# A change to a kernel

A Trainium2 kernel in raw Bass. Each change is traced through the code before it is run; then its result is given, and at the end why.

## The inputs

From the reference program:

~~~python
D_MODEL = 1024
BATCH = 1
SEQ = 256
DEPTH = 2
MIX_WIDTH = D_MODEL
ATT_WIDTH = MIX_WIDTH // 2
FOURIER_WIDTH = MIX_WIDTH - ATT_WIDTH
N_HEADS = 8
HEAD_DIM = ATT_WIDTH // (2 * N_HEADS)
V_HEAD_DIM = 2 * HEAD_DIM
N_FGROUPS = 4
FGROUP_DIM = FOURIER_WIDTH // N_FGROUPS
IN_COLS = 3 * ATT_WIDTH + FOURIER_WIDTH
D_FF = ((8 * D_MODEL + 3 * 256 - 1) // (3 * 256)) * 256
Q_BLOCK = 128
LN_EPS = 1e-5
SUBLN_EPS = 1e-5
ALPHA = (2.0 * DEPTH) ** 0.25
BETA = (8.0 * DEPTH) ** -0.25
LAMBDA_STD = 0.1
DEPTH_2 = 1
N_ATTN_HEADS = 8
HEAD_DIM_2 = 64
ATTN_WIDTH = N_ATTN_HEADS * HEAD_DIM_2
N_CONV_GROUPS = 8
CONV_GROUP_DIM = 64
CONV_WIDTH = N_CONV_GROUPS * CONV_GROUP_DIM
CONV_KSIZE = 3
D_FF_2 = 2816
N_SUBLAYERS = 3
N_MOD = 3
EPS = 1e-6
FFN_RES_WEIGHT = 0.5
MIX_IN_WIDTH = 3 * CONV_WIDTH + 3 * ATTN_WIDTH + 2 * D_MODEL
_drawn_inputs = setup_inputs
def setup_inputs(seed=0):
    out = dict(first_inputs(seed))
    for name, value in second_inputs(seed + 1).items():
        if name != "x":
            out[name + "_2"] = value
    return out
def setup_inputs(seed=0):
    import zlib
    import numpy as np
    out = dict(_drawn_inputs(seed))
    spreads = {}
    factors = {'ln_in_g': 4.515,
     'ln_in_b': 3.253,
     'lam_params': 4.548,
     'subln_g': 8.0,
     'b_f': 8.0,
     'ln1_g': 3.511,
     'ln1_b': 3.409,
     'ln2_g': 3.604,
     'ln2_b': 3.498,
     'norm1_g_2': 8.0,
     'norm2_g_2': 7.262,
     'b_merge_2': 8.0,
     'norm3_g_2': 64.0,
     'final_g_2': 7.961,
     'w_attn_out_2': 3.144}
    for name, (base, spread) in spreads.items():
        noise = np.random.default_rng([zlib.crc32(name.encode()), seed]).standard_normal(out[name].shape)
        drawn = base * np.exp(spread * noise) if base else spread * noise
        out[name] = __import__('jax').numpy.asarray(drawn.astype(out[name].dtype))
    for name, factor in factors.items():
        out[name] = (out[name] * factor).astype(out[name].dtype)
    return out
~~~

## The kernel

This version passes the check below. Parts that the changes do not touch are left out, as marked.

~~~python
import math
from contextlib import ExitStack
import numpy as np
import concourse.bass as bass
from concourse import mybir
F32 = mybir.dt.float32
F32R = mybir.dt.float32r
ALU = mybir.AluOpType
ACT = mybir.ActivationFunctionType
AX_X = mybir.AxisListType.X
P = 128
S = 256
D = 1024
KT = D // P
DEPTH = 2
HEADS = 8
ATT = 512
HD = 32
VD = 64
GROUPS = 4
FF = 2816
FT = FF // (2 * P)
# ... lines 23 to 30 left out
MODS = 3 * KT
SHIFT_SCALE = 2 * KT
HALF = 512
# ... lines 34 to 39 left out
LNI_G, LNI_B, C_COL, B_ADA, NORM_G, B_MERGE, CONV_W = 0, 8, 16, 24, 96, 120, 136
COMMON_COLS = CONV_W + 12
IDENT, TRI, ONES, MASK, DFT_S, DFT_C, DIST, Q_SCALE = 0, 128, 256, 384, 768, 1024, 1280, 1792
# ... lines 43 to 48 left out
def fused_blocks(nc, x, stream, ada, w_f, layer_params, common_params, rows, consts32, out):
    with ExitStack() as ctx:
        def sb(name, shape, dt=F32):
            return ctx.enter_context(nc.sbuf_tensor(name, shape, dt))
        def sem(name):
            return ctx.enter_context(nc.semaphore(name))
# ... lines 55 to 61 left out
        x_full = sb("x_full", [P, 4, S])
# ... lines 63 to 72 left out
        cp = sb("cp", [P, COMMON_COLS])
        c_act = sb("c_act", [P, KT])
        mods = sb("mods", [P, 72])
# ... lines 76 to 81 left out
        work = sb("work", [P, WORK])
# ... lines 83 to 88 left out
        gate_act = view(2 * S)
        hidden = view(2 * S)
# ... lines 91 to 108 left out
        lam_prod = view(2 * HD)
        v_at = used[0]
        v_s = view(2 * ATT).rearrange("p (m n) -> p m n", m=2)
        used[0] = v_at
# ... lines 113 to 118 stand in the diff
        gate_b = view(4 * S).rearrange("p (k n) -> p k n", k=4)
        gate_c = view(4 * S).rearrange("p (k n) -> p k n", k=4)
# ... lines 121 to 132 left out
        ident = c32[:, IDENT:IDENT + P]
        tri = c32[:, TRI:TRI + P]
        ones = c32[:, ONES:ONES + P]
# ... lines 136 to 156 left out
        B = [banks[:, i, :] for i in range(8)]
        GATE, UP = banks[:, 0:2, :], banks[:, 2:4, :]
# ... lines 159 to 166 stand in the diff
        chunk_done = sem("chunk_done")
        consts_landed = sem("consts_landed")
# ... lines 169 to 177 left out
        gate_rows_landed = sem("gate_rows_landed")
        final_row_landed = sem("final_row_landed")
# ... lines 180 to 185 stand in the diff
        gates_kept = sem("gates_kept")
        gate_sums_kept = sem("gate_sums_kept")
# ... lines 188 to 192 left out
        summed = sem("summed")
# ... lines 194 to 214 left out
        first_full_ready = sem("first_full_ready")
# ... lines 216 to 220 left out
        gate_ready = sem("gate_ready")
        up_rest_kept = sem("up_rest_kept")
        up_ready = sem("up_ready")
        silu_done = sem("silu_done")
# ... lines 225 to 287 left out
        def back(n):
            return n if n < 2 * DEPTH else n - 1
        def half_of(n, m):
            return 2 * n + m if n not in (4, 5) else 4 + n + 2 * m
# ... lines 292 to 299 stand in the diff
        FFN1_T = DEPTH * LAYER_CHUNKS // SLOTS
        assert LAYER_CHUNKS % SLOTS == 0 and (3 * FT) % SLOTS == 0
# ... lines 302 to 304 left out
        def _(sp):
            for b in range(4):
                sp.dma_start(h[:, b // 2, b % 2 * HALF:(b % 2 + 1) * HALF],
                             x[b // 2 * P:(b // 2 + 1) * P, b % 2 * HALF:(b % 2 + 1) * HALF]).then_inc(x_landed[b], 16)
# ... lines 309 to 323 left out
            for b in range(4):
                sp.wait_ge(out_ready, b + 1)
                sp.dma_start(out[b // 2 * P:(b // 2 + 1) * P, b % 2 * HALF:(b % 2 + 1) * HALF],
                             z[:, b // 2, b % 2 * HALF:(b % 2 + 1) * HALF]).then_inc(stored, 16)
            sp.wait_ge(stored, 64)
        @block.gpsimd
        def _(pool):
# ... lines 331 to 392 left out
            pool.wait_ge(h_ready, 4 * (2 * DEPTH) + 4)
# ... lines 394 to 399 left out
        def _(pe):
# ... lines 401 to 427 left out
            def high_row(n, k):
                if k == 0:
                    pe.wait_ge(first_hi_ready, back(n) + 1)
                elif k < CASTS:
                    pe.wait_ge(x_hi_ready, (CASTS - 1) * back(n) + k)
                else:
                    pe.wait_ge(last_hi_ready, (KT - CASTS) * back(n) + k - CASTS + 1)
            def low_row(n, k):
                pe.wait_ge(x_ready, 8 * back(n) + k + 1)
            def split_projection(t, j, pair):
                pe.wait_ge(lo_ready, 3 * t + (j + 1))
                wh, wl = chunk(w_hi, j % SLOTS, KT), chunk(w_lo, j % SLOTS, KT)
                for k in range(KT):
                    for n in range(2):
                        cols = slice(n * P, (n + 1) * P)
                        nc.tensor.matmul(pair[:, n, :], wh[:, k, cols], x_parts[:, k, :, :].rearrange("p a n -> p (a n)"),
                                         start=k == 0, stop=False, skip_group_check=True)
                        last = nc.tensor.matmul(pair[:, n, 0:S], wl[:, k, cols], x_hi[:, k, :], start=False,
# ... lines 446 to 453 stand in the diff
                    high_row(n_in, k)
                    for part in (wh, wl):
                        for n in range(2):
                            nc.tensor.matmul(pair[:, n, 0:S], part[:, k, n * P:(n + 1) * P], x_hi[:, k, :],
                                             start=k == 0 and part is wh, stop=False, skip_group_check=True)
                    low_row(n_in, k)
                    for n in range(2):
                        last = nc.tensor.matmul(pair[:, n, S:2 * S], wh[:, k, n * P:(n + 1) * P], x_lo[:, k, :],
                                                start=False, stop=k == KT - 1, skip_group_check=True)
                last.then_inc(chunk_done, 1)
            def second_projection(t, j, pair):
                wh, wl = chunk(w_hi, j % SLOTS, KT), chunk(w_lo, j % SLOTS, KT)
                pe.wait_ge(hi_ready, 3 * t + (j + 1))
                for k in range(KT):
                    for n in range(2):
                        nc.tensor.matmul(pair[:, n, :], wh[:, k, n * P:(n + 1) * P],
                                         x_parts[:, k, :, :].rearrange("p a n -> p (a n)"), start=k == 0, stop=False,
                                         skip_group_check=True)
# ... lines 472 to 524 left out
            def last_to_residual(n, t, j, sources, before=lambda k: None, between=lambda: None, spare=None):
# ... lines 526 to 537 left out
                pe.wait_ge(left_added, HALVED.index(n) + 1)
                to_residual(t, j, sources[0], False, banks=(3,), part=right, done=chunk_done)
                to_residual(t, j + 1, sources[1], False, banks=(3,), stop=True, part=right, done=chunk_done)
            def transposes(n):
                for b in range(4) if n in FIRST_Z else (0, 2, 1, 3):
# ... lines 543 to 549 left out
                    for k in range(4 * c, 4 * c + 4):
                        if m == 1 and k in (0, 2, 4):
                            pe.wait_ge(z_ready, made + k // 2 + 1)
                        last = nc.tensor.transpose(XT[k // 2][:, k % 2 * S + m * P:k % 2 * S + (m + 1) * P],
                                                   z[:, m, k * P:(k + 1) * P], ident)
# ... lines 555 to 561 stand in the diff
                pe.wait_ge(hid_ready, step + 1)
                to_residual(t, j, (hid_hi, hid_lo, (0, 1)), first, done=chunk_done)
            def last_downs(n, t, j, step):
                def between():
                    pe.wait_ge(hid_ready, step + 2)
                    if n in HALVED:
                        pe.wait_ge(gate_ready, step + 2)
                pe.wait_ge(hid_ready, step + 1)
                last_to_residual(n, t, j, ((hid_hi, hid_lo, (0, 1)), (hid_hi2, hid_lo2, (0, 1))), between=between,
                                 spare=B[0] if n in HALVED else None)
            def ffn(t, j, f, n_in, with_ada):
                def gate_up(t, j, i):
                    pe.wait_ge(gate_ready, FT * f + i)
                    split_projection(t, j, GATE)
# ... lines 576 to 591 stand in the diff
            def sum_gates(f, pair, free=lambda c: None):
                for c in range(2):
                    free(c)
                    at = SHIFT_SCALE * P + c * HALF
                    nc.tensor.matmul(pair[c][:, :], ones, ada_acc[:, at:at + HALF], start=True, stop=True)\
# ... lines 597 to 607 stand in the diff
                    nc.tensor.matmul(B[0][:, 0:P], ones_r[:, :], ones_r[:, :], start=True, stop=True,
                                     skip_group_check=True)
            warm_up(30)
            pe.wait_ge(ident_landed, 16)
            for l in range(DEPTH):
# ... lines 613 to 634 left out
                def values(h):
                    pe.wait_ge(aT_ready, 8 * l + (h + 1))
                    bank = B[2 + h // 4]
                    for m in range(2):
                        at = m * S + h % 4 * VD
                        for kk in range(2):
                            last = nc.tensor.matmul(bank[:, at:at + VD], aT_s[:, h % 2, kk, m * P:(m + 1) * P],
                                                    v_s[:, kk, h * VD:(h + 1) * VD], start=kk == 0, stop=kk == 1,
                                                    skip_group_check=True)
                    last.then_inc(o_done, 1)
                def fourier_tables(l, pair):
                    pe.wait_ge(consts_landed, 16)
                    pe.wait_ge(wf_landed, 16 * DEPTH)
# ... lines 648 to 655 left out
                def fourier_features(f):
                    pe.wait_ge(folded_ready, 4 * l + 2 * f + 2)
                    for g in (2 * f, 2 * f + 1):
                        for c in range(2):
                            at = (2 * (g % 2) + c) * P
                            last = nc.tensor.matmul(B[f][:, at:at + P], folded[:, c, g, :],
                                                    tables[:, c, g * P:(g + 1) * P], start=True, stop=True,
                                                    skip_group_check=True)
# ... lines 664 to 675 left out
                def transpose_o(f):
                    pe.wait_ge(on_ready, 2 * l + (f + 1))
                    for e in range(2):
                        for m in range(2):
                            last = nc.tensor.transpose(B[2 + f][:, e * S + m * P:e * S + (m + 1) * P],
                                                       on_s[:, f, m, e * P:(e + 1) * P], ident)
# ... lines 682 to 686 left out
                        pe.wait_ge(mix_a_ready, 2 * l + (k // 2 + 1))
                def mixed_row(i, tile, banks=range(4)):
# ... lines 689 to 707 stand in the diff
                transpose_a(0)
                projection(t, Q1, B[0], x_hi, x_lo, ks=range(6, 8))
# ... lines 710 to 756 left out
                if l > 0:
                    sum_gates(l - 1, B[0:2])
# ... lines 759 to 761 left out
                if l > 0:
                    pe.wait_ge(gate_sums_kept, 2 * l)
# ... lines 764 to 774 stand in the diff
            def z_scores(p):
                if p >= 1:
# ... lines 777 to 785 left out
            def remainders(h):
# ... lines 787 to 792 left out
                for i, part in enumerate((soft_hi[h % 2], soft_lo[h % 2])):
                    nc.tensor.matmul(bank[:, 0:384], tri_r[:, :], part, start=i == 0, stop=False,
                                     skip_group_check=True)
                    last = nc.tensor.matmul(bank[:, P:S], ones_r[:, :], part[:, S:S + P], start=False, stop=i == 1,
                                            skip_group_check=True)
                last.then_inc(rem_done, 1)
            def values2(p):
# ... lines 800 to 802 left out
                for i, (cols, moving) in enumerate(((slice(0, S), slice(0, S)), (slice(P, S), slice(S, S + P)))):
                    for u in range(2):
# ... lines 805 to 807 left out
                        last = nc.tensor.matmul(bank[u * VD:(u + 1) * VD, cols], v_mix[:, i, h * VD:(h + 1) * VD],
                                                log_a[:, h % 4, moving], start=i == 0, stop=i == 1,
# ... lines 810 to 818 stand in the diff
                    pe.wait_ge(proj_evac, EV + j - 3)
                elif 6 <= j < 12:
# ... lines 821 to 867 left out
        def _(act):
            def split(t, j, first=False):
                act.wait_ge(raw_landed[j % SLOTS], landed(t, j))
                if not first:
                    act.wait_ge(chunk_done, 3 * t + (j - 2))
                nc.scalar.activation(w_hi[j % SLOTS][:, :], raw[j % SLOTS][:, :], ACT.Copy).then_inc(hi_ready, 1)
            def split_half(t, j, half):
                cols = slice(half * (CH // 2), (half + 1) * (CH // 2))
                if half == 0:
                    act.wait_ge(raw_landed[j % SLOTS], landed(t, j))
                    act.wait_ge(chunk_done, 3 * t + (j - 2))
                last = nc.scalar.activation(w_hi[j % SLOTS][:, cols], raw[j % SLOTS][:, cols], ACT.Copy)
                if half == 1:
                    last.then_inc(hi_ready, 1)
            def input_full(n, gain, shift, ks=range(KT)):
                for k in ks:
                    act.wait_ge(transposed, 4 * back(n) + k // 2 + 1)
# ... lines 885 to 889 left out
                    if k >= 4:
                        act.wait_ge(x_ready, 8 * back(n) + k - 3)
                    nc.scalar.activation(x_full[:, k % 4, :], source, ACT.Identity, bias=shift(k), scale=gain(k))\
                        .then_inc(x_full_ready, 1)
                    if k >= CASTS:
                        act.wait_ge(x_full_ready, 7 * back(n) + k)
                        nc.scalar.activation(x_hi[:, k, :], x_full[:, k % 4, :], ACT.Copy).then_inc(last_hi_ready, 1)
            def first_scaled(n):
# ... lines 898 to 901 left out
                for b in range(2):
                    cols = slice(b * HALF, (b + 1) * HALF)
                    if n < 4:
                        if n > 0:
                            act.wait_ge(summed, 4 * (n - 1) + b + 1)
# ... lines 907 to 912 left out
            def sums_of_squares(n, banks=range(4)):
                for b in banks:
                    cols = slice(b % 2 * HALF, (b % 2 + 1) * HALF)
                    if b == 3 and n in HALVED:
                        act.wait_ge(left_summed, HALVED.index(n) + 1)
# ... lines 918 to 922 left out
                    else:
                        act.wait_ge(summed, 4 * (n - 2) + b + 1)
                    nc.scalar.activation(z[:, b // 2, cols], h[:, b // 2, cols], ACT.Square, scale=D ** -0.5,
                                         accum_out=squares[:, b:b + 1]).then_inc(squares_done, 1)
            def ffn(t, j, f, final=False):
# ... lines 928 to 931 left out
                def silu(n):
                    act.wait_ge(gate_ready, n + 1)
                    act.wait_ge(hidden_ready, n)
                    nc.scalar.activation(gate_act, gate_rest, ACT.Silu).then_inc(silu_done, 1)
# ... lines 936 to 955 left out
                act.wait_ge(gate_ready, FT * f + 1)
                nc.scalar.activation(gate_act, gate_rest, ACT.Silu).then_inc(silu_done, 1)
# ... lines 958 to 970 left out
                with act.Fori(0, FT - 3) as i:
                    step(t + i, j + 5, FT * f + i + 2)
                t = t + (FT - 3)
                gate_rest_out(t, j + 5)
                split(t, j + 8)
                silu(FT * f + (FT - 1))
                up_rest_out(t, j + 5, FT * f + (FT - 1))
# ... lines 978 to 983 stand in the diff
                for c in range(2):
                    act.wait_ge(gates_reduced, 2 * f + c + 1)
                    nc.scalar.activation(gate_sums[:, c * HALF:(c + 1) * HALF], pair[c][:, :], ACT.Copy)\
                        .then_inc(gate_sums_kept, 1)
            def layer_columns(l, gain, shift):
                return lambda k: lp[l][:, gain + k:gain + k + 1], lambda k: lp[l][:, shift + k:shift + k + 1]
            def modulation_columns(i):
                return lambda k: gains[:, i, k:k + 1], lambda k: mods[:, MODS * i + k:MODS * i + k + 1]
            act.dma_start(c32[:, 0:TRI], consts32[:, 0:TRI]).then_inc(ident_landed, 16)
            act.dma_start(cp[:, :], common_params).then_inc(common_landed, 16)
            act.wait_ge(common_landed, 16)
            nc.scalar.activation(c_act[:, :], cp[:, C_COL:C_COL + KT], ACT.Silu).then_inc(c_act_ready, 1)
            first_scaled(0)
            act.wait_ge(first_half_landed, 16)
            nc.scalar.activation(w_hi[0][:, 0:CH // 4], raw[0][:, 0:CH // 4], ACT.Copy).then_inc(first_half_hi, 1)
            for l in range(DEPTH):
                t = LT * l
                def keep_tokens(j, out):
                    act.wait_ge(chunk_done, 3 * t + (j + 1))
                    for m in range(2):
                        nc.scalar.activation(out[:, m, :], B[m][:, :], ACT.Copy).then_inc(proj_evac, 1)
                def keep_fourier(j):
                    f = j - U0
                    act.wait_ge(chunk_done, 3 * t + (j + 1))
                    nc.scalar.activation(u_s[:, 2 * f:2 * f + 2, :], B[1][:, :].rearrange("p (g n) -> p g n", g=2),
                                         ACT.Copy).then_inc(proj_evac, 1)
# ... lines 1010 to 1022 left out
                def keep_tables(l, pair):
                    for c in range(2):
                        act.wait_ge(tables_done, 2 * l + c + 1)
                        nc.scalar.activation(tables[:, c, :], pair[c][:, :], ACT.Copy).then_inc(tables_kept, 1)
# ... lines 1027 to 1041 left out
                def keep_spectrum(f):
                    act.wait_ge(spectrum_done, 2 * l + f + 1)
                    nc.scalar.activation(spectrum[:, f, :], B[f][:, :], ACT.Copy).then_inc(spectrum_kept, 1)
# ... lines 1045 to 1050 left out
                def mix_fourier(g):
                    act.wait_ge(y_full_ready, 4 * l + (g + 1))
                    nc.scalar.activation(mix_hi[:, 4 + g, :], y_full[:, g % 2, :], ACT.Copy).then_inc(mix_f_hi, 1)
# ... lines 1054 to 1068 left out
                if l == 0:
                    input_full(0, *columns, range(0, 2))
                    nc.scalar.activation(w_hi[0][:, CH // 4:CH // 2], raw[0][:, CH // 4:CH // 2], ACT.Copy)\
                        .then_inc(first_half_hi, 1)
                    act.wait_ge(raw_landed[0], 16)
                    nc.scalar.activation(w_hi[0][:, CH // 2:], raw[0][:, CH // 2:], ACT.Copy).then_inc(hi_ready, 1)
                input_full(2 * l, *columns, range(2 if l == 0 else 0, KT // 2))
                if l == 0:
# ... lines 1077 to 1082 stand in the diff
                nc.scalar.activation(lam_exp, lam_sum, ACT.Exp).then_inc(lam_exp_ready, 1)
                keep_tokens(V1, v_s)
# ... lines 1085 to 1134 left out
                if l > 0:
                    keep_gate_sums(l - 1, B[0:2])
# ... lines 1137 to 1140 left out
                ffn(t, G0, l)
            split(FFN1_T, 1)
# ... lines 1143 to 1159 stand in the diff
                bank = (B[2 + j % 2] if j < 4 else B[j % 2])[:, :].rearrange("p (m n) -> p m n", m=2)
                if j < 2:
                    if j == 1:
                        for m in range(2):
                            nc.scalar.activation(v_mix[:, m, :], B[m][:, :], ACT.Copy).then_inc(proj_evac, 1)
# ... lines 1165 to 1170 left out
                nc.scalar.activation(out, bank, ACT.Copy, scale=scale).then_inc(proj_evac, 1)
# ... lines 1172 to 1182 left out
            def soft_round(h):
# ... lines 1184 to 1186 left out
                nc.scalar.activation(soft_hi[h % 2], soft[h % 3], ACT.Copy).then_inc(soft_hi_ready, 1)
# ... lines 1188 to 1190 left out
            def heads_hi(p):
                act.wait_ge(o2_done, 2 * p + 2)
                nc.scalar.activation(mix_hi[:, p, :], B[6 + p % 2][:, 0:S], ACT.Copy).then_inc(o2_hi, 1)
            def conv_round(n):
                act.wait_ge(conv_step, 4 * n + 4)
                nc.scalar.activation(mix_hi[:, 4 + n, :], conv_y[:, n, :], ACT.Copy).then_inc(conv_hi, 1)
# ... lines 1197 to 1254 left out
        def _(dve):
            def split(t, j):
                dve.wait_ge(hi_ready, 3 * t + (j + 1))
                nc.vector.tensor_tensor(w_lo[j % SLOTS][:, :], raw[j % SLOTS][:, :],
                                        w_hi[j % SLOTS][:, :].bitcast(F32), ALU.subtract).then_inc(lo_ready, 1)
# ... lines 1260 to 1285 left out
            def layer_residual(n, chunks, banks=range(4)):
                dve.wait_ge(h_ready, 4 * n)
                for b in banks:
                    bank_summed(n, b, chunks)
                    nc.vector.scalar_tensor_tensor(tile_of(h, b), tile_of(h, b), ALPHA, RES[b][:, :], ALU.mult,
                                                   ALU.add).then_inc(summed, 1)
                    dve.wait_ge(summed, 4 * (n - 1) + b + 1)
# ... lines 1293 to 1299 left out
            def layer_scaled(n):
                dve.wait_ge(inv_root_ready, 2 * n + 2)
                for b, start, stop in LAST_Z:
                    nc.vector.tensor_scalar(piece_of(z, b, start, stop), piece_of(h, b, start, stop), moments[:, 1, 0:1],
                                            inv_root[:, 1:2], ALU.subtract, ALU.mult).then_inc(z_ready, 1)
            LEFT, RIGHT = slice(HALF, HALF + S), slice(HALF + S, D)
            def gated_residual(n, chunks):
# ... lines 1307 to 1310 left out
                def gated_left(source, step, done):
                    nc.vector.scalar_tensor_tensor(z[:, 1, LEFT], source, factor, gate_rows[:, i, LEFT], ALU.mult,
                                                   ALU.mult).then_inc(left_gated, 1)
                    dve.wait_ge(left_gated, 2 * at + step)
                    nc.vector.tensor_tensor(h[:, 1, LEFT], h[:, 1, LEFT], z[:, 1, LEFT], ALU.add).then_inc(done, 1)
# ... lines 1316 to 1318 left out
                for b in range(4):
# ... lines 1320 to 1328 left out
                    nc.vector.scalar_tensor_tensor(z[:, b // 2, cols], RES[b][:, HALF - (cols.stop - cols.start):HALF],
                                                   factor, gate_rows[:, i, cols], ALU.mult, ALU.mult).then_inc(gated, 1)
                    dve.wait_ge(gated, 4 * i + b + 1)
                    nc.vector.tensor_tensor(h[:, b // 2, cols], h[:, b // 2, cols], z[:, b // 2, cols], ALU.add)\
                        .then_inc(summed, 1)
                    if b == 2:
                        sum_of_squares(n, 0)
            def sum_of_squares(n, m):
# ... lines 1337 to 1348 left out
                nc.vector.tensor_scalar(spread[:, m:m + 1], squares[:, 2 * m:2 * m + 1], squares[:, 2 * m + 1:2 * m + 2],
                                        RMS_EPS, ALU.add, ALU.add).then_inc(spread_ready, 1)
            def rms_scaled(n, m, banks=range(4)):
                dve.wait_ge(inv_root_ready, half_of(n, m) + 1)
                for b, start, stop in LAST_Z if m == 1 else ((0, 0, HALF), (1, 0, HALF)):
                    if b not in banks:
                        continue
                    nc.vector.tensor_scalar(piece_of(z, b, start, stop), piece_of(h, b, start, stop),
                                            inv_root[:, m:m + 1], None, ALU.mult).then_inc(z_ready, 1)
            def rms_norm(n, t, j):
                if n == 5:
                    split_part(t, j, 0, 1)
                else:
# ... lines 1362 to 1374 stand in the diff
                nc.vector.tensor_tensor(x_lo[:, 0, :], x_full[:, 0, :], x_hi[:, 0, :].bitcast(F32), ALU.subtract)\
                    .then_inc(x_ready, 1)
            def input_split(n, ks):
                for k in ks:
                    dve.wait_ge(x_full_ready, 7 * back(n) + k)
                    if k < CASTS:
                        nc.vector.tensor_copy(x_hi[:, k, :], x_full[:, k % 4, :]).then_inc(x_hi_ready, 1)
                        dve.wait_ge(x_hi_ready, (CASTS - 1) * back(n) + k)
                    else:
                        dve.wait_ge(last_hi_ready, (KT - CASTS) * back(n) + k - CASTS + 1)
                    nc.vector.tensor_tensor(x_lo[:, k, :], x_full[:, k % 4, :], x_hi[:, k, :].bitcast(F32),
                                            ALU.subtract).then_inc(x_ready, 1)
            def modulation_column(i):
# ... lines 1388 to 1397 stand in the diff
                    .then_inc(mods_step, 1)
            def keep_gates(f):
                dve.wait_ge(gate_rows_landed, 48)
                for c in range(2):
                    dve.wait_ge(gate_sums_kept, 2 * f + c + 1)
                    row = gate_rows[:, f, c * HALF:(c + 1) * HALF]
                    nc.vector.tensor_tensor(row, gate_sums[:, c * HALF:(c + 1) * HALF], row, ALU.add)\
                        .then_inc(gates_kept, 1)
            def ffn(t, j, f, with_ada, final=False):
                def gate_summed(n):
                    dve.wait_ge(gate_rest_kept, n + 1)
                    rest = gate_rest.rearrange("p (a n) -> p a n", a=2)
                    nc.vector.tensor_tensor(rest, GATE[:, :, 0:S], rest, ALU.add).then_inc(gate_ready, 1)
                def after_up(n, first=False):
                    dve.wait_ge(up_rest_kept, n + 1)
                    rest = up_sum.rearrange("p (a n) -> p a n", a=2)
                    nc.vector.tensor_tensor(rest, UP[:, :, 0:S], rest, ALU.add).then_inc(up_ready, 1)
# ... lines 1415 to 1418 left out
                    nc.vector.tensor_tensor(hidden, gate_act, up_sum, ALU.mult).then_inc(hidden_ready, 1)
# ... lines 1420 to 1425 left out
                def ada_tile(i):
# ... lines 1427 to 1429 left out
                    nc.vector.tensor_scalar(acc, ada_raw[:, 0, :], c_act[:, 0:1], None, ALU.mult).then_inc(ada_step, 1)
                    for k in range(1, KT):
                        dve.wait_ge(ada_step, KT * a + k)
                        nc.vector.scalar_tensor_tensor(acc, ada_raw[:, k, :], c_act[:, k:k + 1], acc, ALU.mult,
                                                       ALU.add).then_inc(ada_step, 1)
                def step(t, j, n, i):
# ... lines 1436 to 1442 left out
                    if with_ada:
# ... lines 1444 to 1449 stand in the diff
                gate_summed(FT * f + 1)
                split(t, j + 5)
                after_up(FT * f + 1)
                split(t, j + 6)
                dve.wait_ge(chunk_done, 3 * t + (j + 5))
                hidden_lo(FT * f + 1)
# ... lines 1456 to 1474 left out
            for l in range(DEPTH):
                t = LT * l
                layer_scaled(2 * l)
                if l == 0:
                    dve.wait_ge(common_landed, 16)
                    first_row(0, cp[:, LNI_G:LNI_G + 1], cp[:, LNI_B:LNI_B + 1])
# ... lines 1481 to 1486 left out
                                            w_hi[0][:, CH // 2:].bitcast(F32), ALU.subtract).then_inc(lo_ready, 1)
# ... lines 1488 to 1494 stand in the diff
                    input_split(2 * l, range(KT // 2, KT))
# ... lines 1496 to 1499 left out
                dve.wait_ge(params_landed, 16 * DEPTH)
                lam_rows = lp[l][:, LAM_ROWS:LAM_ROWS + 4 * HD]
                nc.vector.tensor_tensor(lam_prod, lam_rows[:, 0:2 * HD], lam_rows[:, 2 * HD:4 * HD], ALU.mult)\
# ... lines 1503 to 1520 left out
                def combine(h):
# ... lines 1522 to 1527 left out
                    for m in range(2):
                        nc.vector.scalar_tensor_tensor(probs[:, h % 3, 0, m, :], probs[:, h % 3, 1, m, :],
                                                       ratios[:, m:m + 1], probs[:, h % 3, 0, m, :], ALU.mult,
                                                       ALU.add).then_inc(a_ready, 1)
# ... lines 1532 to 1538 left out
                def bias_columns():
                    dve.wait_ge(first_done, l + 1)
                    nc.vector.scalar_tensor_tensor(y_bias, B[2][:, 0:GROUPS], S ** -0.5, lp[l][:, B_F:B_F + GROUPS],
                                                   ALU.mult, ALU.add).then_inc(y_bias_ready, 1)
# ... lines 1543 to 1578 left out
                def mix_attention(f):
                    dve.wait_ge(mix_a_hi, 2 * l + (f + 1))
                    nc.vector.scalar_tensor_tensor(mix_lo[:, 2 * f:2 * f + 2, :],
                                                   B[2 + f][:, :].rearrange("p (e n) -> p e n", e=2), subg,
                                                   mix_hi[:, 2 * f:2 * f + 2, :].bitcast(F32), ALU.mult,
                                                   ALU.subtract).then_inc(mix_a_ready, 1)
                dve.wait_ge(lam_exp_ready, l + 1)
# ... lines 1586 to 1591 stand in the diff
                add_bias(1)
                combine(0)
# ... lines 1594 to 1639 left out
            def last_rows(m):
                for b in (2 * m, 2 * m + 1):
                    nc.vector.scalar_tensor_tensor(tile_of(z, b), tile_of(h, b), moments[:, m, 0:1],
                                                   gain_rows[:, 0, b % 2 * HALF:(b % 2 + 1) * HALF], ALU.subtract,
                                                   ALU.mult).then_inc(y_ready, 1)
                dve.wait_ge(inv_root_ready, half_of(4, m) + 1)
                for b in (2 * m, 2 * m + 1):
                    dve.wait_ge(y_ready, b + 1)
                    nc.vector.scalar_tensor_tensor(tile_of(h, b), tile_of(z, b), inv_root[:, m:m + 1],
                                                   gain_rows[:, 1, b % 2 * HALF:(b % 2 + 1) * HALF], ALU.mult,
                                                   ALU.add).then_inc(h_ready, 1)
# ... lines 1651 to 1668 left out
            split(MIX_T, 1)
            input_split(6, range(KT // 2, KT))
            t = MIX_T
            split(t, 2)
            split(t, 3)
            dve.wait_ge(consts_landed, 16)
            nc.vector.memset(vpad[:, :, 0:2], 0.0).then_inc(pads_ready, 1)
# ... lines 1676 to 1681 stand in the diff
                    dve.wait_ge(o2_done, h - 3)
                nc.vector.tensor_tensor(log_a[:, h % 4, :], B[2 + h % 2][:, 0:384], cap, ALU.min).then_inc(capped, 1)
            def softplus(h):
# ... lines 1685 to 1687 left out
                nc.vector.scalar_tensor_tensor(soft[h % 3], log_a[:, h % 4, :], 0.0, remain[:, h % 2, :], ALU.max,
                                               ALU.add).then_inc(soft_raw, 1)
# ... lines 1690 to 1705 left out
            def conv(i):
                dve.wait_ge(chunk_done, 3 * t + 11 + i)
                dve.wait_ge(proj_evac, 8 * DEPTH + 10)
                nc.vector.tensor_tensor(vpad[:, 2 * i:2 * i + 2, 2:S + 2],
                                        B[i][:, :].rearrange("p (m n) -> p m n", m=2), gate_c[:, 2 * i:2 * i + 2, :],
                                        ALU.mult).then_inc(cx_evac, 1)
                dve.wait_ge(cx_evac, i + 1)
                dve.wait_ge(pads_ready, 1)
                for n in (2 * i, 2 * i + 1):
                    y = conv_y[:, n, :]
                    tap = [cp[:, CONV_W + 4 * w + n:CONV_W + 4 * w + n + 1] for w in range(3)]
                    nc.vector.tensor_scalar(y, vpad[:, n, 0:S], tap[0], None, ALU.mult).then_inc(conv_step, 1)
# ... lines 1718 to 1722 left out
                    nc.vector.tensor_tensor(y, y, gate_b[:, n, :], ALU.mult).then_inc(conv_step, 1)
# ... lines 1724 to 1749 left out
            for j, banks in ((20, B[2:4]), (21, B[4:6])):
                dve.wait_ge(chunk_done, 3 * t + j + 1)
                dve.wait_ge(proj_evac, 8 * DEPTH + 18)
                for q in range(2):
                    p = 2 * (j - 20) + q
                    nc.vector.tensor_tensor(branch[:, 2 * p:2 * p + 2, :],
                                            banks[q][:, :].rearrange("p (m n) -> p m n", m=2),
                                            sig_a[:, 2 * p:2 * p + 2, :], ALU.mult).then_inc(branch_a, 1)
                split(t, j + 3)
            for j, banks in ((22, B[6:8]), (23, B[0:2])):
                dve.wait_ge(chunk_done, 3 * t + j + 1)
                for q in range(2):
                    p = 2 * (j - 22) + q
                    nc.vector.tensor_tensor(sig_b[:, 2 * p:2 * p + 2, :],
                                            banks[q][:, :].rearrange("p (m n) -> p m n", m=2),
                                            sig_b[:, 2 * p:2 * p + 2, :], ALU.mult).then_inc(branch_b, 1)
                for q in range(2):
# ... lines 1767 to 1769 left out
                    nc.vector.tensor_tensor(branch[:, 2 * p:2 * p + 2, :], branch[:, 2 * p:2 * p + 2, :],
                                            sig_b[:, 2 * p:2 * p + 2, :], ALU.add).then_inc(merged_done, 1)
# ... lines 1772 to 1790 left out
            def out_tile(b):
                m = b // 2
                dve.wait_ge(inv_root_ready, 2 * 8 + m + 1)
                nc.vector.scalar_tensor_tensor(tile_of(z, b), tile_of(h, b), inv_root[:, m:m + 1],
                                               gain_rows[:, 0, b % 2 * HALF:(b % 2 + 1) * HALF], ALU.mult,
                                               ALU.mult).then_inc(out_ready, 1)
# ... lines 1797 to 1893 left out
~~~

## The check

Each version is built for the chip and then run in the instruction-level simulator with its race detector on. The run must end, and the outputs must be finite and agree with the reference within bounds. A version can fail by a data race, a semaphore race, a deadlock, NaN or inf, wrong values, a read of memory that it has not written, or a refusal by the build. The simulator fills memory that was never written with NaN and refuses most reads of bytes that still belong to an earlier tile. The race detector takes semaphore waits and drains, with what follows from them, as order. Queue order serves between TensorE's matmuls and transposes, except in the row-tile case below; on another engine it does not order a compute instruction's write after an earlier compute instruction's read, whatever the distance. It also counts as data races, when nothing orders them, two engines on one PSUM bank and 32-partition quadrant, reads included; two matmuls from different row tiles of one tiling mode into one bank and quadrant; and two Pool instructions in which different Q7 cores both read or both write the same 16 partitions, the cores being counted from each operand's start partition. A wait on an engine's compute instruction covers its earlier compute instructions. Most reads of SBUF or PSUM bytes last written under another tensor's name are refused, padding included.

## Change 1, to the kernel above

~~~diff
--- before.py
+++ after.py
@@ -113,6 +113,7 @@
         folded = view(2 * GROUPS * P).rearrange("p (c g n) -> p c g n", c=2, g=GROUPS)
         cosines = view(GROUPS * COS).rearrange("p (g n) -> p g n", g=GROUPS)
         aT_s = work[:, 0:4 * S].rearrange("p (b k n) -> p b k n", b=2, k=2)
+        shift_rows = hidden
         ada_acc = work[:, ffn_end:ffn_end + ADA_STEPS * ADA_COLS]
         ada_raw = work[:, attn_end:attn_end + KT * ADA_COLS].rearrange("p (k n) -> p k n", k=KT)
         used[0] = attn_end
@@ -159,8 +160,7 @@
         RES = B[4:8]
         SCORES = B[4:8]
         XT = B[2:6]
-        def copy_bank(n):
-            return B[0] if n == 5 else B[6]
+        COPY, SHIFTS = B[6], B[7]
         raw_landed = [sem(f"raw_landed{i}") for i in range(SLOTS)]
         hi_ready = sem("hi_ready")
         lo_ready = sem("lo_ready")
@@ -180,6 +180,8 @@
         ada_landed = sem("ada_landed")
         ada_step = sem("ada_step")
         shifts_reduced = sem("shifts_reduced")
+        shift_rows_kept = sem("shift_rows_kept")
+        shifts_turned = sem("shifts_turned")
         gates_reduced = sem("gates_reduced")
         ones_ready = sem("ones_ready")
         ada_kept = sem("ada_kept")
@@ -292,8 +294,10 @@
         FIRST_Z = {0: 0, 1: 1, 2: 2, 3: 3, 5: 4}
         Z_MADE = {0: 0, 1: 3, 2: 6, 3: 9, 4: 12, 5: 12, 6: 15, 7: 20}
         LAST_Z = ((2, 0, S), (2, S, HALF), (3, 0, HALF))
-        HALVED = (7, 8)
+        HALVED = (6, 7, 8)
         CASTS = KT - 2
+        QUARTERS = P // HD
+        assert SHIFT_SCALE == QUARTERS * (HALF // P)
         def landed(t, j):
             return 16 * (t + (j // SLOTS + 1))
         MIX_T = (DEPTH * LAYER_CHUNKS + 3 * FT) // SLOTS
@@ -446,8 +450,6 @@
                                                 stop=k == KT - 1, skip_group_check=True)
                 last.then_inc(chunk_done, 1)
             def entry_projection(t, j, pair, n_in):
-                if n_in == 5:
-                    pe.wait_ge(first_full_ready, back(5) + 1)
                 pe.wait_ge(lo_ready, 3 * t + (j + 1))
                 wh, wl = chunk(w_hi, j % SLOTS, KT), chunk(w_lo, j % SLOTS, KT)
                 for k in range(KT):
@@ -555,7 +557,7 @@
                         if m == 1 and k % 2 == 1:
                             last.then_inc(transposed, 1)
                         if k == 1:
-                            last = nc.tensor.transpose(copy_bank(n)[:, m * P:(m + 1) * P], z[:, m, 0:P], ident)
+                            last = nc.tensor.transpose(COPY[:, m * P:(m + 1) * P], z[:, m, 0:P], ident)
                             if m == 1:
                                 last.then_inc(first_copied, 1)
             def ffn_down(t, j, step, first=False):
@@ -576,16 +578,18 @@
                     pe.wait_ge(up_ready, FT * f + i)
                     split_projection(t, j + 1, UP)
                 entry_projection(t, j, GATE, n_in)
+                if n_in == 5:
+                    turn_shifts(1)
                 second_projection(t, j + 1, UP)
                 gate_up(t, j + 2, 1)
+                if n_in == 5:
+                    pe.wait_ge(ada_kept, 2)
                 ffn_down(t, j + 4, FT * f, first=True)
                 with pe.Fori(0, FT - 3) as i:
                     gate_up(t + i, j + 5, i + 2)
                     ffn_down(t + i, j + 7, FT * f + i + 1)
                 gate_up(t + (FT - 3), j + 5, FT - 1)
                 last_downs((2, 4, 6, 8)[f], t + (FT - 3), j + 7, FT * f + (FT - 2))
-                if with_ada:
-                    sum_shifts(f)
             def left_read(n, c):
                 if c == 1:
                     pe.wait_ge(left_summed, HALVED.index(n) + 1)
@@ -597,11 +601,16 @@
                         .then_inc(gates_reduced, 1)
             def sum_shifts(f):
                 pe.wait_ge(ada_step, KT * ADA_STEPS * (f + 1))
-                pe.wait_ge(gate_ready, FT * f + FT)
-                for q in range(SHIFT_SCALE):
-                    last = nc.tensor.matmul(B[1][:, q:q + 1], ada_acc[:, q * P:(q + 1) * P], ones[:, 0:1],
-                                            start=True, stop=True, skip_group_check=True)
-                last.then_inc(shifts_reduced, 1)
+                pe.wait_ge(summed, 4 * (2, 4, 5)[f])
+                for g in range(QUARTERS):
+                    nc.tensor.matmul(SHIFTS[g * HD:(g + 1) * HD, :], ones[:, 0:HD],
+                                     ada_acc[:, g * HALF:(g + 1) * HALF], start=True, stop=True,
+                                     skip_group_check=True).then_inc(shifts_reduced, 1)
+            def turn_shifts(f):
+                pe.wait_ge(shift_rows_kept, f + 1)
+                for c in range(HALF // P):
+                    last = nc.tensor.transpose(SHIFTS[:, c * P:(c + 1) * P], shift_rows[:, c * P:(c + 1) * P], ident)
+                last.then_inc(shifts_turned, 1)
             def warm_up(count):
                 pe.wait_ge(ones_ready, 1)
                 for _ in range(count):
@@ -689,19 +698,23 @@
                     to_residual(t, O0 + i, (mix_hi, mix_lo, (tile - tile % 2, tile - tile % 2 + 1)), i == 0,
                                 mixed_tile, rows=(tile % 2,), banks=banks,
                                 done=chunk_done if tile % 2 == 1 else None)
+                if l > 0:
+                    sum_shifts(l - 1)
                 transposes(2 * l)
-                if l > 0:
-                    pe.wait_ge(ada_kept, l)
                 for c in range(2):
                     token_projection(t, V0 + c, B[0:2], c, 2 * l)
                 if l == 0:
                     fourier_tables(0, B[6:8])
+                else:
+                    turn_shifts(l - 1)
                 projection(t, Q0, B[2], x_hi, x_lo)
                 projection(t, K0, B[3], x_hi, x_lo)
                 pe.wait_ge(proj_evac, 8 * l + 2)
                 projection(t, Q1, B[0], x_hi, x_lo, ks=range(0, 2))
                 pe.wait_ge(proj_evac, 8 * l + 4)
                 pe.wait_ge(tables_kept, 2 * l + 2)
+                if l > 0:
+                    pe.wait_ge(ada_kept, l)
                 scores(0)
                 projection(t, Q1, B[0], x_hi, x_lo, ks=range(2, 6))
                 scores(1)
@@ -764,11 +777,12 @@
                 else:
                     pe.wait_ge(tables_kept, 4)
                 ffn(t, G0, l, 2 * l + 1, True)
-            sum_gates(1, B[6:8], lambda c: pe.wait_ge(summed, 4 * 3 + c + 3))
+            sum_gates(1, B[0:2], lambda c: pe.wait_ge(gate_ready, FT * DEPTH))
+            sum_shifts(1)
             transposes(5)
             pe.wait_ge(gate_sums_kept, 4)
-            pe.wait_ge(ada_kept, 2)
             ffn(FFN1_T, 0, 2, 5, True)
+            sum_shifts(2)
             transposes(6)
             t = MIX_T
             EV = 8 * DEPTH
@@ -810,9 +824,9 @@
                                                 skip_group_check=True)
                         if i == 1:
                             last.then_inc(o2_done, 1)
-            pe.wait_ge(ada_kept, 3)
             for c in range(2):
                 token_projection(t, c, B[0:2], c, 6)
+            turn_shifts(2)
             for j in range(2, 20):
                 bank = B[2 + j % 2] if j < 4 else B[j % 2]
                 if 4 <= j < 6:
@@ -978,6 +992,9 @@
                 if not final:
                     split(t, j + 9)
                 hidden_hi(FT * f + (FT - 1), hid_hi2)
+            def keep_shift_rows(f):
+                act.wait_ge(shifts_reduced, QUARTERS * (f + 1))
+                nc.scalar.activation(shift_rows, SHIFTS, ACT.Copy).then_inc(shift_rows_kept, 1)
             def keep_gate_sums(f, pair):
                 if f > 0:
                     act.wait_ge(gates_kept, 2 * f)
@@ -1077,6 +1094,8 @@
                     split(t, 1, first=True)
                 input_full(2 * l, *columns, range(KT // 2, KT))
                 split(t, 2, first=l == 0)
+                if l > 0:
+                    keep_shift_rows(l - 1)
                 act.wait_ge(params_landed, 16 * DEPTH)
                 split(t, 3)
                 act.wait_ge(lam_step, 2 * l + 2)
@@ -1143,17 +1162,20 @@
             sums_of_squares(5, (0, 1))
             first_scaled(5)
             sums_of_squares(5, (2, 3))
-            keep_gate_sums(1, B[6:8])
+            keep_gate_sums(1, B[0:2])
             act.wait_ge(mods_step, 1)
             input_full(5, *modulation_columns(0))
+            keep_shift_rows(1)
             split(FFN1_T, 2)
             ffn(FFN1_T, 0, 2)
             sums_of_squares(6, range(3))
-            split(MIX_T, 1)
+            split_half(MIX_T, 1, 0)
             sums_of_squares(6, (3,))
+            split_half(MIX_T, 1, 1)
             act.wait_ge(mods_step, 2)
             input_full(6, *modulation_columns(1))
             t = MIX_T
+            keep_shift_rows(2)
             split(t, 2)
             for j in range(6):
                 act.wait_ge(chunk_done, 3 * t + j + 1)
@@ -1362,13 +1384,11 @@
                     rms_scaled(n, 0, (1,) if n in HALVED else (0, 1))
                 sum_of_squares(n, 1)
                 rms_scaled(n, 1)
-                if n < 7:
-                    keep_shifts(n - 4)
             def first_row(n, gain, shift):
                 dve.wait_ge(first_copied, back(n) + 1)
                 if n > 0:
                     dve.wait_ge(x_ready, 8 * back(n))
-                nc.vector.tensor_scalar(x_full[:, 0, :], copy_bank(n)[:, 0:S], gain, shift, ALU.mult, ALU.add)\
+                nc.vector.tensor_scalar(x_full[:, 0, :], COPY[:, 0:S], gain, shift, ALU.mult, ALU.add)\
                     .then_inc(first_full_ready, 1)
                 dve.wait_ge(first_full_ready, back(n) + 1)
                 dve.wait_ge(first_hi_ready, back(n) + 1)
@@ -1388,10 +1408,11 @@
                 dve.wait_ge(mods_step, i + 1)
                 return gains[:, i, 0:1], mods[:, MODS * i:MODS * i + 1]
             def keep_shifts(f):
-                dve.wait_ge(shifts_reduced, f + 1)
-                nc.vector.tensor_tensor(mods[:, MODS * f:MODS * f + SHIFT_SCALE], B[1][:, 0:SHIFT_SCALE],
-                                        cp[:, B_ADA + MODS * f:B_ADA + MODS * f + SHIFT_SCALE], ALU.add)\
-                    .then_inc(ada_kept, 1)
+                dve.wait_ge(shifts_turned, f + 1)
+                nc.vector.tensor_tensor(mods[:, MODS * f:MODS * f + SHIFT_SCALE].rearrange("p (g c) -> p g c", g=QUARTERS),
+                                        SHIFTS.rearrange("p (c g r) -> p g c r", g=QUARTERS, r=HD)[:, :, :, 0],
+                                        cp[:, B_ADA + MODS * f:B_ADA + MODS * f + SHIFT_SCALE]
+                                        .rearrange("p (g c) -> p g c", g=QUARTERS), ALU.add).then_inc(ada_kept, 1)
                 dve.wait_ge(ada_kept, f + 1)
                 nc.vector.scalar_tensor_tensor(gains[:, f, :], mods[:, MODS * f + KT:MODS * f + 2 * KT], 1.0,
                                                cp[:, NORM_G + KT * f:NORM_G + KT * f + KT], ALU.add, ALU.mult)\
@@ -1444,6 +1465,8 @@
                         ada_tile(i)
                 gate_summed(FT * f)
                 split(t, j + 3)
+                if f == 2:
+                    keep_shifts(1)
                 after_up(FT * f, first=True)
                 split(t, j + 4)
                 hidden_lo(FT * f)
@@ -1488,7 +1511,6 @@
                     input_split(0, range(KT // 2, KT))
                     split(t, 1)
                 else:
-                    keep_shifts(l - 1)
                     first_row(2 * l, lp[l - 1][:, LN2_G:LN2_G + 1], lp[l - 1][:, LN2_B:LN2_B + 1])
                     input_split(2 * l, range(1, KT // 2))
                     split(t, 1)
@@ -1586,6 +1608,8 @@
                 nc.vector.tensor_scalar(neg_lam, lam_exp[:, 1:2], lam_exp[:, 0:1], lp[l][:, LAM_INIT:LAM_INIT + 1],
                                         ALU.subtract, ALU.subtract).then_inc(neg_lam_ready, 1)
                 split(t, 4)
+                if l > 0:
+                    keep_shifts(l - 1)
                 split(t, 5)
                 dve.wait_ge(neg_lam_ready, l + 1)
                 add_bias(0)
@@ -1676,6 +1700,8 @@
             nc.vector.tensor_copy(tri_r[:, :], tri).then_inc(tri_ready, 1)
             for j in range(1, 6):
                 split(t, j + 3)
+                if j == 2:
+                    keep_shifts(2)
             def cap_scores(h):
                 dve.wait_ge(z_done, h + 1)
                 if h >= 4:
~~~

### Trace

1. Hunks, in order.
- `shift_rows = hidden`: an alias of a [P, 512] view of `work`.
- `copy_bank` becomes `COPY, SHIFTS = B[6], B[7]`.
- New semaphores `shift_rows_kept`, `shifts_turned`.
- `HALVED` gains 6; `QUARTERS` = 4, with an assert.
- `entry_projection` loses the `first_full_ready` wait for n_in 5; `transposes` writes `COPY`.
- PE `ffn`: `turn_shifts(1)` and an `ada_kept` wait when n_in is 5; the `sum_shifts` at its end goes.
- `sum_shifts` is rewritten to four 32-row outputs in B[7]; `turn_shifts` is new.
- PE layer 1, entry 5 and the mix: calls move; the `ada_kept` waits of layer 1 and entry 5 move and the mix's goes; `sum_gates(1)` goes to B[0:2].
- ACT: `keep_shift_rows` at three places, and `split_half` for MIX_T chunk 1.
- DVE: `keep_shifts` reads B[7] through a 4-D view and is called later, at three new places.

2. Shapes. SHIFT_SCALE = 2*8 = 16 and QUARTERS*(HALF//P) = 4*4 = 16, so the assert holds. In `sum_shifts`, `ones[:, 0:HD]` is [128, 32] and `ada_acc[:, g*HALF:(g+1)*HALF]` is [128, 512]. The output is partitions 32g to 32g+31 of one bank, 512 fp32, exactly 2 KiB. Start partitions 0/32/64/96 are legal column tiles per the Trainium skill's TensorE page. The four share all 128 input rows, so they are not different row tiles, and each clears only its own quadrant's written-bits.

3. Index mapping. After the sums, row 32g+r, column 128c+q holds the sum of `ada_acc` column 512g+128c+q. Transposing block c gives out[q, 128c+32g+r]. The read `"p (c g r) -> p g c r"` at r=0 gives [q, g, c], added into `mods` column 4g+c. The old q-th column was `ada_acc[:, q*P:(q+1)*P]` with q = 4g+c. The values agree. DVE has one PSUM input and writes SBUF; ACT reads PSUM and writes SBUF. Both are legal.

4. Does `sum_gates(1)` now read `ada_acc` too early? It used to follow the `ada_step` wait inside `ffn`. It now waits `gate_ready` 11*2 = 22. The 22nd increment is the last `gate_summed` of f=1; by ACT's printed order, the loop has FT-3 = 8 trips and that gate follows it. `ada_tile(i)` is called inside the DVE `step`. If all ADA_STEPS tiles lie in those trips, increment 22 comes after them in DVE order and its wait covers them. The DVE tail is left out, but `ada_tile` appears only in `step`. `sum_shifts(1)` also waits `ada_step` itself.

5. Banks B[0:2] for `sum_gates(1)`. `gate_summed` reads GATE columns 0:S and first waits `gate_rest_kept`, ACT's read of the other half. So 22 covers both readers. ACT then copies both sums, and `pe.wait_ge(gate_sums_kept, 4)` stands before `ffn(FFN1_T, ...)` rewrites B[0]. COPY is no longer in B[0], so the removed `first_full_ready` wait guarded nothing that remains.

6. B[7] before each sum. The waits are `summed` 8, 16 and 20. Layer residuals 1 to 4 give 16 increments. Residual 6 adds four, since `sums_of_squares` waits 4*(6-2)+b+1 = 17 to 20. DVE's bank 3 read is the last of each group, so B[7] is free each time.

7. Layer 1 trace. PE runs `sum_shifts(0)` (shifts_reduced 4), transposes(2), V0, V1, then waits `shift_rows_kept` 1. ACT supplies it after `input_full` and `split(t, 2)`, which need transposes, DVE's x rows and a past chunk. PE turns, then runs Q0, K0 and part of Q1, and waits `ada_kept` 1 before `scores(0)` writes B[4:8]. Can DVE be stuck before `keep_shifts(0)`? It needs `split(t, 4)`, hence ACT's split after chunk index 1, already issued by PE. It does not need scores; `add_bias(0)` comes after it. The wait closes without a cycle.

8. Entry 5 trace. `input_full(5)` waits `mods_step` 1 and uses `modulation_columns(0)`, made by `keep_shifts(0)`. It does not need `keep_shifts(1)`. ACT then copies B[7] (shifts_reduced 8). PE turns after the entry projection. DVE runs gate_summed(22), giving `gate_ready` 23, then split(j+3), then `keep_shifts(1)`. PE's `gate_up(…, 1)` needs `gate_ready` 23 and `up_ready` 23; the latter follows `keep_shifts(1)`, whose `shifts_turned` 2 is already issued. `ada_kept` 2 is awaited before the first `ffn_down` writes B[4:8]. `first_row(5)`'s read of B[6] is earlier on DVE, so the same wait covers it.

9. Is `hidden` overwritten while PE turns it in f=2? DVE's first product into `hidden` is in or after `after_up(..., first=True)`, past `dve.wait_ge(shifts_turned, 2)`. ACT's write follows the f=1 readers through DVE's residual, z and the transposes. Closed.

10. `hidden` under attention and mix views. In layer 1, ACT's `keep_tokens(V1, v_s)` waits only for chunk V1, which precedes `turn_shifts(0)`; DVE's `lam_prod` write is also unordered with it. In the mix, ACT's `v_mix` write at j=1 and DVE's `vpad` memset are unordered with `turn_shifts(2)`. A race follows only if one of these overlaps `hidden`. `aT_s` occupies columns 0 to 1023, but its writes come after `scores(0)`, which follows `ada_kept`. `gate_act` and `hidden` are early FFN views; `v_s` comes after many attention views; `used[0] = attn_end` stands just before the mix views `gate_b` and `gate_c`. The offsets of `v_s`, `lam_prod`, `v_mix` and `vpad` are left out, so this stays open, with no printed overlap.

11. The columns of `ada_acc` that `sum_shifts` reads now live until the next layer's start. `sum_shifts(f)` is issued before the transposes. DVE and ACT writes of the next phase follow waits on those transposes, and a wait on a PE instruction covers its earlier ones. The next `ada_tile` of f=1 or f=2 comes after the matching `keep_shifts`. Ordered.

12. HALVED with 6. `last_downs` waits `gate_ready` 33, then may use B[0] as spare. The right-half chunks follow `left_added` 1. DVE needs squares of banks 0 and 1, which ACT computes before `split_half(MIX_T, 1, 0)`. That half waits for chunk_done 3*MIX_T-1, released after `left_added`; ACT's last `hidden_hi` is already issued. The earlier `split(t, j+9)` waits only for chunk index j+6, the last up. `split_half` increments `hi_ready` once, as `split` did. The z pieces number 2+3 = 5, matching `Z_MADE` 15 to 20. The indices `HALVED.index(n)` shift together for 6, 7 and 8 where printed; the setting of `at` is left out.

13. Mix trace. `sum_shifts(2)`, transposes(6), two token projections, then `turn_shifts(2)`. ACT's copy follows `input_full(6)`, which needs `mods_step` 2 from step 8. DVE's `keep_shifts(2)` comes after split(t, 5) and before any `cap_scores`. `values2` waits for `a_exp_ready`, which follows `cap_scores`, so no write of B[6 + p % 2] can overtake it. Early projections use B[0] to B[3]. No cycle appears.

14. No printed line gives a fault. The riskiest new access is PE's read of `shift_rows` in the reused `hidden` bytes: closed for the FFN by `shifts_turned`, and for attention and mix resting on unseen offsets. The second risk is the unseen HALVED plumbing. The forecast is a pass, with a data race as the alternative.

Verdict before the run: it passes the check (chance of passing: 75 in 100).

### Result

The version passed the check. It also gave the right result on a Trainium2 chip.

## Why change 1 passed

A near version failed with a data race:

~~~text
RaceCondition: Single-core race (core 0)
WRITE(work) without proper synchronization with prior op READ(work) which is PE instruction #3269, but this WRITE is only synchronized with PE instructions through #3268.
Prior Instruction I-2731 :  PE Matmult wait:S[shift_rows_kept]>=2 out=[dt.float32@bank_set+3584:[[4096, 128], [1, 128]]] in=[dt.float32@c32_set:[[1796, 128], [1, 128]], dt.float32@work_set:[[10888, 128], [1, 128]]] start_tensor_calc=True stop_tensor_calc=True is_transpose=True tile_size=(128, 128) tile_position=(0, 0) 
[cut]
~~~

From that version to this one:

~~~diff
--- before.py
+++ after.py
@@ -114,5 +114,5 @@
         cosines = view(GROUPS * COS).rearrange("p (g n) -> p g n", g=GROUPS)
         aT_s = work[:, 0:4 * S].rearrange("p (b k n) -> p b k n", b=2, k=2)
-        shift_rows = gate_act
+        shift_rows = hidden
         ada_acc = work[:, ffn_end:ffn_end + ADA_STEPS * ADA_COLS]
         ada_raw = work[:, attn_end:attn_end + KT * ADA_COLS].rearrange("p (k n) -> p k n", k=KT)
~~~

The case could most easily have broken where PE's `turn_shifts(1)` reads `shift_rows` after the entry projection, while ACT and DVE already run the gate stage.

In the near version `shift_rows = gate_act`. The message names PE's transpose, waiting `shift_rows_kept` >= 2, as the reader of `work`; its output offset 3584 = 7*512 is B[7]. The write is ordered only through PE #3268, one instruction before that transpose, #3269. The message does not name the writer. It is likely ACT's first `nc.scalar.activation(gate_act, gate_rest, ACT.Silu)`: it depends on `gate_ready` 23, which rests on the entry projection's `chunk_done`, and that increment precedes the transposes.

With `shift_rows = hidden` the next writer is DVE's `nc.vector.tensor_tensor(hidden, gate_act, up_sum, ALU.mult)`. For f = 2 it stands after `keep_shifts(1)`, whose `dve.wait_ge(shifts_turned, f + 1)` waits for 2. The last transpose raises that count, and a wait on it covers the earlier three.

The rule that decides is the check's, as the message applies it: a write needs a semaphore path from another engine's earlier read of the same bytes. It also holds for the chip, because the Trainium skill's overview calls unsynced concurrent access by independent engines a real hazard. This version gave the right result on the chip; the near version on a chip: not run.

The trace in hindsight. Step 9 decided it: it asked "Is `hidden` overwritten while PE turns it in f=2?" and closed on `shifts_turned` 2, the same wait that the near version's `gate_act` writer did not pass.



Step 10 rested on left-out offsets for `v_s`, `lam_prod`, `v_mix` and `vpad`. The pass shows that the simulator found no unordered overlap with `hidden` there, without giving the offsets. Step 4 rested partly on the left-out DVE tail and step 12 on the left-out setting of `at`. The pass shows no fault in the check from either.

To carry over. When a staging buffer is aliased to a scratch view, find the first later writer of those bytes on every engine and check that it waits for the staging buffer's last reader, not merely for a matmul issued before that reader.
